# A change to a kernel

A Trainium2 kernel in raw Bass. Each change is traced through the code before it is run; then its result is given, and at the end why.

## The inputs

From the reference program:

~~~python
D_MODEL = 1024
BATCH = 1
SEQ = 256
DEPTH = 2
BRANCH_WIDTH = 512
N_BRANCHES = 3
SWA_Q_HEADS = 8
SWA_KV_HEADS = 2
SWA_GROUP = SWA_Q_HEADS // SWA_KV_HEADS
SWA_HEAD_DIM = BRANCH_WIDTH // SWA_Q_HEADS
WINDOW = 128
N_BUCKETS = 32
MAX_DISTANCE = 128
CONV_CHANNELS = BRANCH_WIDTH
CONV_WIDTH = 31
MLA_HEADS = 8
MLA_Q_RANK = 256
MLA_KV_RANK = 128
MLA_NOPE_DIM = 64
MLA_ROPE_DIM = 32
MLA_V_DIM = BRANCH_WIDTH // MLA_HEADS
ROPE_THETA = 10000.0
Q_BLOCK = 128
D_FF = 4 * D_MODEL
EPS = 1e-6
NEG_INF = -1e30
IN_SPLIT_SIZES = (
    SWA_Q_HEADS * SWA_HEAD_DIM,
    SWA_KV_HEADS * SWA_HEAD_DIM,
    SWA_KV_HEADS * SWA_HEAD_DIM,
    2 * CONV_CHANNELS,
    MLA_Q_RANK,
    MLA_KV_RANK,
    MLA_ROPE_DIM,
    N_BRANCHES * D_MODEL,
)
IN_COLS = sum(IN_SPLIT_SIZES)
IN_SPLIT_POINTS = tuple(sum(IN_SPLIT_SIZES[: i + 1]) for i in range(len(IN_SPLIT_SIZES) - 1))
DEPTH_2 = 1
GRID_W = 64
CTX_LEN = 256
H_RET = 4
RET_DK = 128
RET_DV = 128
RET_W = H_RET * RET_DV
def setup_inputs(seed=0):
    out = dict(first_inputs(seed))
    for name, value in second_inputs(seed + 1).items():
        if name != "x":
            out[name + "_2"] = value
    return out
def setup_inputs(seed=0):
    import zlib
    import numpy as np
    out = dict(_drawn_inputs(seed))
    spreads = {}
    factors = {'swa_sinks': 5.902,
     'g_q_norm': 4.025,
     'g_kv_norm': 3.303,
     'b_conv_ln': 3.579,
     'norm_mix_post_2': 4.203,
     'norm_ffn_post_2': 6.246,
     'gdn_a_log_2': 2.812,
     'ret_gn_w_2': 4.008,
     'gdn_norm_w_2': 4.677}
    for name, (base, spread) in spreads.items():
        noise = np.random.default_rng([zlib.crc32(name.encode()), seed]).standard_normal(out[name].shape)
        drawn = base * np.exp(spread * noise) if base else spread * noise
        out[name] = jnp.asarray(drawn.astype(out[name].dtype))
    for name, factor in factors.items():
        out[name] = (out[name] * factor).astype(out[name].dtype)
    return out
~~~

## The kernel

This version passes the check below. Parts that the changes do not touch are left out, as marked.

~~~python
from contextlib import ExitStack
import numpy as np
import concourse.bass as bass
import concourse.mybir as mybir
ALU = mybir.AluOpType
ACT = mybir.ActivationFunctionType
AX = mybir.AxisListType
F32 = mybir.dt.float32
I32 = mybir.dt.int32
F32R = mybir.dt.float32r
P = 128
D = 1024
T = 256
KT = D // P
LAYERS = 2
# ... lines 16 to 20 left out
FF_TILES = 32
SEG = ((0, 128), (128, 384))
CHUNK = 4096
SLOTS = 4
# ... lines 25 to 44 left out
PLACE_PAIRS = tuple((n, n + 1) for n in range(0, MAIN_RING, 2))
# ... lines 46 to 63 left out
ORDER_OF_UNITS = unit_order()
# ... lines 65 to 68 left out
        for kind, r, _, _ in unit_parts(u):
# ... lines 70 to 80 left out
def piece_places():
    users = [[] for _ in range(MAIN_RING)]
    out = {}
    def last_use(a):
# ... lines 85 to 87 left out
        return 2 * ENTRIES[n][0] + 2 + (kind == "down")
    def other(a):
        return next((sum(pair) - a for pair in PLACE_PAIRS if a in pair), None)
    for n, kind in PIECES:
        if kind == "gate":
            pair = min(PLACE_PAIRS, key=lambda p: (max(last_use(a) for a in p), p))
        if kind == "down":
            place = min(range(MAIN_RING), key=lambda a: (last_use(a), -(last_use(other(a)) if other(a) is not None else 999), a))
        else:
            place = pair[kind == "up"]
# ... lines 98 to 100 left out
PLACE_OF = piece_places()
# ... lines 102 to 128 left out
def tables():
# ... lines 130 to 150 left out
    for n in range(7):
        b = 1 << n
        pair = (i[:, None] // (2 * b)) == (i[None, :] // (2 * b))
        low = pair & ((i[:, None] // b) % 2 == 1) & ((i[None, :] // b) % 2 == 0)
# ... lines 155 to 166 left out
PAIRS = (["q0", "q1", "kv", "cq", "ckv"] + ["u0", "u1", "c_norm", "u2", "u3"]
# ... lines 168 to 170 left out
         + [f"up{i}" for i in range(16)] + [f"down{i}" for i in range(4)])
# ... lines 172 to 174 left out
def at(l, per_layer, n):
    return l * per_layer + n
def build(nc, stream, experts, params_once, params_layer, consts, positions, ctx_t, x_t, small, wt_rows, out):
    with ExitStack() as ctx:
# ... lines 179 to 182 left out
        ps = ctx.enter_context(nc.psum_tensor("ps", [P, 8, 512], F32))
        mem_at = -(-nc.sbuf_base // 32) * 32
        mem = sb("mem", [P, SLOTS * CHUNK + ARENA])
        arena = mem[:, SLOTS * CHUNK:]
        def placed(name, at_, dims, dt=F32R):
            return nc.alloc_sbuf_tensor_at(name, [P, *dims], dt, offset=mem_at + 4 * at_)
# ... lines 189 to 192 left out
        lay_all = sb("lay_all", [P, LAYERS, LP_COLS])
# ... lines 194 to 218 left out
        relu = placed("relu", SLOTS * CHUNK + 22528, [2, 512], F32)
        rot = carve(24568, KT * T // 2)
        stat = carve(25600, 2, T)
        hx = carve(26112, KT, T)
        sq_in = carve(26112, KT, T)
        ARENA_AT = SLOTS * CHUNK
# ... lines 225 to 234 stand in the diff
        def x_gained(l):
            return carve(23552 if l else 6144, KT, T)
        bias_at = -(-nc.sbuf_base // 32) * 32
        bias = sb("bias", [P, HEADS, 384])
        rope_at = -(-nc.sbuf_base // 32) * 32
# ... lines 240 to 269 left out
        landed = [sem(f"chunk_or_expert_landed_{s}") for s in range(SLOTS)]
        used = [sem(f"chunk_used_{s}") for s in range(SLOTS)]
        full = [sem(f"bank_full_{b}") for b in range(2)]
        free = [sem(f"bank_free_{b}") for b in range(2)]
# ... lines 274 to 312 left out
        s_hd = sem("hidden_ready")
        s_hh = sem("hidden_rounded")
        s_wh = sem("weights_rounded_ready")
        s_wl = sem("weights_rest_ready")
        s_wu = sem("weights_half_used")
        s_end = sem("x_ready")
# ... lines 319 to 324 left out
                ins.then_inc(self.s, 1)
                self.eng.wait_ge(self.s, self.n)
            def restart(self):
                self.eng.sem_clear(self.s)
                self.n = 0
        def bank_of(name):
# ... lines 331 to 342 stand in the diff
        LAYER_AT = MOD_CHUNKS
        MIX_AT = MOD_CHUNKS + LAYERS * LAYER_CHUNKS
        MOD_FIRST = 4
        RK, RV, GK, GV, RQ, GQ, MIX_REST = (MIX_AT + c for c in range(7))
        ORDER = [LAYER_AT + c for c in range(LAYERS * LAYER_CHUNKS)]
# ... lines 348 to 350 left out
        S_BANK, T_BANK, Y_BANK = 2, 4, 6
# ... lines 352 to 367 left out
        def copy_bias_tile(act, i):
            act.wait_ge(s_bf, i + 1)
            nc.scalar.copy(bias_tile(i), ps[:, 2 + i, :]).then_inc(s_bc, 1)
# ... lines 371 to 445 left out
        main_at = [PIECE * n for n in range(6)] + [3 * CHUNK + PIECE, SLOTS * CHUNK] + [SLOTS * CHUNK + 4872 + PIECE * n for n in range(4)]
        main_place = [placed(f"expert_main_{n}", a, [PIECE], F32) for n, a in enumerate(main_at)]
        main_pair = {p[0]: placed(f"expert_main_{p[0]}_{p[1]}", main_at[p[0]], [CHUNK], F32) for p in PLACE_PAIRS}
        spare_in = [placed(f"spare_in_{n}", SLOTS * CHUNK + 13064 + CHUNK * n, [CHUNK], F32) for n in range(2)]
        spare_out = [placed(f"spare_out_{n}", SLOTS * CHUNK + a, [PIECE], F32) for n, a in enumerate((21256, 23304))]
        xg = [mem[:, 3 * CHUNK + 1024 * n:3 * CHUNK + 1024 * (n + 1)].rearrange("p (k s) -> p k s", k=KT) for n in range(2)]
        own_slot = placed("own_slot", SLOTS * CHUNK + 2824, [16, P])
        in_unit = placed("in_unit", 3 * CHUNK + 2048, [16, 3, UNITS])
# ... lines 454 to 458 left out
        y_hi = placed("y_rounded", SLOTS * CHUNK + 2824, [D])
        y_lo = placed("y_rest", SLOTS * CHUNK + 3848, [D])
# ... lines 461 to 526 left out
        for i, (q, s) in enumerate(STEPS):
# ... lines 528 to 533 left out
            for n in range(1, 4):
                F2 += [f"U{n}_{g}{d}" for d in range(2)]
# ... lines 536 to 539 left out
                F2 += [f"W0{n}_{g}{d}" for d in range(2)] + ([f"early{3 * i + 1}"] if n == 2 else []) + [f"W1{n}_{g}{d}" for d in range(2)]
                for d in range(2):
                    F2 += ([f"XU{n}_{g}{d}"] if n < 3 else []) + [f"UX{n}_{g}{d}"]
# ... lines 543 to 554 left out
        events = {name: sem(name) for name in (
# ... lines 556 to 559 left out
            "combined", "rows_copied", "rows_stored", "silu_done", "gathered_copied", "hidden_copied", "y_by_scalar",
# ... lines 561 to 570 left out
        main_landed = landed + [sem(f"expert_landed_{n}") for n in range(SLOTS, MAIN_RING)]
        counted = [16 * (NCHUNK // SLOTS) if n < SLOTS else 0 for n in range(MAIN_RING)]
# ... lines 573 to 576 left out
        def main_wait(pe, n, *kinds):
            for kind in kinds:
                place, _, earlier = PLACE_OF[n, kind]
                pe.wait_ge(main_landed[place], counted[place] + 16 * (earlier + 1))
        def in_wait(pe, n):
            if ENTRIES[n][1] == "main":
                main_wait(pe, n, "gate", "up")
# ... lines 584 to 586 left out
        def out_wait(pe, n):
            if ENTRIES[n][1] == "main":
                main_wait(pe, n, "down")
# ... lines 590 to 600 left out
        def main_free(eng, n, kind):
# ... lines 602 to 605 left out
            if used_by == "down":
# ... lines 607 to 629 left out
        def second_tensor(pe):
            pend = [SLOTS - 1]
            chunk_at = [LAYERS * LAYER_CHUNKS]
            ones_m = ones[:, :]
            def mul(o, lhs, rhs, start, stop, **kw):
                mm = nc.tensor.matmul(o, lhs, rhs, start=start, stop=stop, **kw)
                if pend and start and not stop:
                    mm.then_inc(used[pend.pop()], 1)
                return mm
            def take():
                c = chunk_at[0]
                chunk_at[0] += 1
                pe.wait_ge(landed[c % SLOTS], 16 * (c // SLOTS + 1))
                return slot_raw[c % SLOTS][:, :]
            def spent():
                assert not pend
                pend.append((chunk_at[0] - 1) % SLOTS)
            def done(mm, name):
                mm.then_inc(full2[b2(name)], 1)
            def stats(name, src, nk, n, o=0):
                room(pe, name)
                for k in range(nk):
                    mm = mul(bank2(name)[:, o:o + n], ones_m, src(k), k == 0, k == nk - 1)
                done(mm, name)
            def mod_chunk(i):
                w = take().rearrange("p (f k n) -> p k f n", f=4, k=KT)
                room(pe, f"m{i}")
                for k in range(KT):
                    j = k % 4
                    mm = mul(bank2(f"m{i}", 4)[32 * j:32 * j + 32], csil_w[:, k, :], w[:, k], k < 4, k >= 4)
                done(mm, f"m{i}")
                spent()
            def turn_mod(name, first):
                room(pe, name)
                for i in range(first, first + 4):
                    pe.wait_ge(E_("mod_rows"), i + 1)
                    for f in range(4):
                        o = 2 * (4 * (i - first) + f)
                        mm = nc.tensor.matmul(bank2(name)[:, o:o + 2], mod_row(i)[:, f * P:(f + 1) * P], lane[:, 0:2], start=True, stop=True)
                    mm.then_inc(E_("mod_turned"), 1)
                done(nc.tensor.matmul(bank2(name)[:, 64:66], mod_row(first + 3)[:, 0:P], lane[:, 0:2], start=True, stop=True), name)
# ... lines 671 to 676 stand in the diff
            pe.wait_ge(E_("pairs_summed"), 2)
            stats("fin", lambda k: sq_x[:, k, :], 2, T)
            for i in range(1, MOD_FIRST):
                mod_chunk(i)
            pe.wait_ge(E_("pairs_summed"), 3)
            stats("xnorm", lambda k: sq2[:, k, 0:T], 2, T)
            turn_mod("mt0", 0)
            def token_tiles(nm, w, tiles):
                for t in tiles:
# ... lines 686 to 688 left out
                    for k in range(KT):
                        if nm == "rk" and t == 0 and k % 2 == 0:
                            pe.wait_ge(E_("modulated"), k // 2 + 1)
                        mm = mul(bank2(f"{nm}{t}"), hT[:, k, t * P:(t + 1) * P], w[:, k * 512:(k + 1) * 512], k == 0, k == KT - 1)
                    done(mm, f"{nm}{t}")
            def conv_features(nm):
                w = take()
                for h in range(4):
                    room(pe, f"{nm}{h}")
                    for k in range(KT):
                        mm = mul(bank2(f"{nm}{h}"), w[:, (h * KT + k) * P:(h * KT + k + 1) * P], hT[:, k, :], k == 0, k == KT - 1)
                    done(mm, f"{nm}{h}")
                spent()
            def features(names, w, rhs, nk, o=0):
                for i, name in enumerate(names):
                    room(pe, name)
                    for j in range(2):
                        for k in range(nk):
                            a = o + ((2 * i + j) * nk + k) * P
                            mm = mul(bank2(name, 2)[:, j, :], w[:, a:a + P], rhs(k), k == 0, k == nk - 1)
                    done(mm, name)
            def unit_sums(names, src, first):
                for i, name in enumerate(names):
                    pe.wait_ge(E_("unit_squares"), first + i)
# ... lines 713 to 741 left out
            for t in range(4):
                for k in range(KT):
                    mm = mul(bank2("gab")[:, 16 * t:16 * t + 16], hT[:, k, t * P:(t + 1) * P], w_small[:, 16 * k:16 * k + 16], k == 0, k == KT - 1)
# ... lines 745 to 809 left out
            def early(n):
# ... lines 811 to 814 left out
                for k in range(KT):
                    a = ((n % 4) * KT + k) * P
                    mm = mul(bank2(name)[:, 0:T], early_chunk[0][:, a:a + P], xh(k), k == 0, k == KT - 1)
# ... lines 818 to 926 left out
            def squares_part(first):
                def part(k):
                    pe.wait_ge(E_("squares"), first + k // 2)
# ... lines 930 to 941 left out
        def experts_tensor(pe):
# ... lines 943 to 964 left out
            def shared_in(t, first, last):
                main_wait(pe, 0, "gate", "up")
# ... lines 967 to 996 left out
            main_wait(pe, 0, "down")
            pe.wait_ge(E_("hidden_copied"), 2)
# ... lines 999 to 1017 left out
            def rows_of(i, j):
                _, _, first, width = unit_parts(ORDER_OF_UNITS[i])[j]
                return slice(first, first + width)
            def gate_up(i):
                pe.wait_ge(E_("gathered_copied"), 2 * i + 2)
                pe.wait_ge(E_("hidden_copied"), 2 + i)
# ... lines 1024 to 1036 left out
            def down(i):
                pe.wait_ge(E_("hidden_copied"), i + 3)
# ... lines 1039 to 1086 left out
        def second_scalar(act):
            link = Step(act, E_("scalar_step_2"))
            A = nc.scalar.activation
            for i in range(4):
                act.wait_ge(s_end, 4 * (LAYERS - 1) + i + 1)
                A(sq_x[:, 2 * i:2 * i + 2, :], xT[:, 2 * i:2 * i + 2, :], ACT.Square).then_inc(E_("squares"), 1)
            act.wait_ge(s_end, 4 * LAYERS)
            act.dma_start(c2, consts[:, CP_FIRST:]).then_inc(E_("loads2"), 16)
            act.dma_start(w_small, small).then_inc(E_("loads2"), 16)
            def copy_mod(i):
# ... lines 1097 to 1099 left out
                nc.scalar.copy(mod_row(i), bank2(f"m{i}")).then_inc(E_("mod_rows"), 1)
# ... lines 1101 to 1105 left out
            for i in range(4):
                act.wait_ge(E_("x_steps"), i + 1)
                A(sq2[:, 2 * i:2 * i + 2, 0:T], xT[:, 2 * i:2 * i + 2, :], ACT.Square).then_inc(E_("squares"), 1)
# ... lines 1109 to 1138 left out
            def conv_input(name, dst, dims):
                got(act, name)
                nc.scalar.copy(dst, bank2(name, dims)).then_inc(E_("conv_inputs"), 1)
# ... lines 1142 to 1152 left out
            for h in range(4):
                act.wait_ge(E_("convs"), h + 1)
                link(A(gkT[:, h, :], gkT[:, h, :], ACT.Silu))
                A(gkt[:, h, :, :].rearrange("p h d -> p (h d)"), gkT[:, h, :], ACT.Square).then_inc(E_("unit_squares"), 1)
# ... lines 1157 to 1159 left out
            for i in range(2):
                act.wait_ge(E_("convs"), 2 * i + 6)
                link(A(gqT[:, 2 * i:2 * i + 2, :], gqT[:, 2 * i:2 * i + 2, :], ACT.Silu))
                A(gvt[:, i, :, :].rearrange("p (a h) d -> p a (h d)", a=2), gqT[:, 2 * i:2 * i + 2, :], ACT.Square).then_inc(E_("unit_squares"), 1)
# ... lines 1164 to 1323 left out
            for i in range(4):
                got(act, f"wo{i}")
                A(sq_post[:, 2 * i:2 * i + 2, :], bank2(f"wo{i}", 2), ACT.Square, scale=0.5).then_inc(E_("squares"), 1)
            act.wait_ge(E_("mean_squares"), 12)
            A(stat3[:, 0:T], stat3[:, 0:T], ACT.Sqrt).then_inc(E_("roots"), 1)
            for i in range(4):
                act.wait_ge(E_("x_steps"), i + 5)
                A(sq_post[:, 2 * i:2 * i + 2, :], xT[:, 2 * i:2 * i + 2, :], ACT.Square).then_inc(E_("squares"), 1)
# ... lines 1332 to 1339 left out
        def experts_scalar(act, link):
# ... lines 1341 to 1343 left out
            for i in range(4):
                act.wait_ge(E_("turned"), i + 1)
                nc.scalar.copy(rows_in[1 + i // 2][:, 512 * (i % 2):512 * (i % 2) + 512], ps[:, 4 + i, :]).then_inc(E_("rows_copied"), 1)
# ... lines 1347 to 1351 left out
            def copy_hidden(dst, bank, n):
                act.wait_ge(E_("hidden_turned"), n)
                nc.scalar.copy(dst, ps[:, bank, 0:256].rearrange("p (k s) -> p k s", k=2)).then_inc(E_("hidden_copied"), 1)
            for t in range(2):
                copy_hidden(hidT[:, t, :, :], t, t + 1)
            def copy_gathered(i, half):
                act.wait_ge(E_("gathered"), 2 * i + half + 1)
                nc.scalar.copy(xg[i % 2][:, 4 * half:4 * half + 4, :], ps[:, rows_bank(i, half), :].rearrange("p (k s) -> p k s", k=4)).then_inc(E_("gathered_copied"), 1)
            for half in range(2):
                copy_gathered(0, half)
            for i in range(UNITS):
# ... lines 1363 to 1370 left out
                for half in range(2):
# ... lines 1372 to 1374 left out
                    nc.scalar.copy(y_hi[:, 512 * half:512 * half + 512], ps[:, 2 + half, :]).then_inc(E_("y_by_scalar"), 1)
# ... lines 1376 to 1390 left out
        def sync_tail(sp):
            for s in range(SLOTS):
                sp.wait_ge(used[s], NCHUNK // SLOTS + 1)
# ... lines 1394 to 1451 left out
        def second_vector(dve):
            link = Step(dve, E_("vector_step_2"))
            tt, ts, stt = nc.vector.tensor_tensor, nc.vector.tensor_scalar, nc.vector.scalar_tensor_tensor
# ... lines 1455 to 1459 left out
            def sum_pairs(sq, first):
                for i in range(1, 4):
                    dve.wait_ge(E_("squares"), first + i)
# ... lines 1463 to 1882 left out
            def hidden(dst, src, bank, weight, n):
                dve.wait_ge(E_("silu_done"), n)
                if weight is None:
                    tt(dst, src, ps[:, bank, 256:512], ALU.mult).then_inc(E_("expert_hidden_ready"), 1)
                else:
                    stt(dst, src, weight, ps[:, bank, 256:512], ALU.mult, ALU.mult).then_inc(E_("expert_hidden_ready"), 1)
# ... lines 1889 to 1966 left out
            for i in range(UNITS):
# ... lines 1968 to 1972 left out
                for half in range(2):
                    dve.wait_ge(E_("y_by_scalar"), 2 * i + half + 1)
                    o = slice(512 * half, 512 * half + 512)
                    tt(y_lo[:, o], ps[:, 2 + half, :], y_hi[:, o].bitcast(F32), ALU.subtract).then_inc(E_("y_by_vector"), 1)
# ... lines 1977 to 1991 left out
        def _(sp):
# ... lines 1993 to 2000 left out
            for i, chunk in enumerate(ORDER):
                if i == 0:
                    continue
                sp.wait_ge(used[i % SLOTS], i // SLOTS + 1)
                sp.dma_start(slot_raw[i % SLOTS][:, :], stream[chunk]).then_inc(landed[i % SLOTS], 16)
# ... lines 2006 to 2010 left out
        def _(pool):
            spare_loads(pool)
        @block.tensor
        def _(pe):
# ... lines 2015 to 2018 left out
            def mul(o, lhs, rhs, start, stop):
                mm = nc.tensor.matmul(o, lhs, rhs, start=start, stop=stop)
                if pending and start and not stop:
                    mm.then_inc(used[pending.pop()], 1)
                return mm
# ... lines 2024 to 2027 left out
            for l in range(LAYERS):
# ... lines 2029 to 2033 left out
                def done(mm, name, chunk=None):
                    mm.then_inc(full[bank_of(name)], 1)
# ... lines 2036 to 2075 left out
                for i in range(4):
                    if i == 2:
                        pe.wait_ge(s_cq, at(l, 3, 2))
                        wait_free(pe, "c_norm", l)
                        for k in range(2):
                            nc.tensor.matmul(pair("c_norm")[:, 0, :], ones_m, csq[:, k, :], start=(k == 0), stop=(k == 1))
                        done(nc.tensor.matmul(pair("c_norm")[:, 1, :], ones_m, csq[:, 2, :], start=True, stop=True), "c_norm")
# ... lines 2083 to 2101 left out
                for t in range(2):
                    wait_free(pe, f"vup{t}", l)
                    done(nc.tensor.matmul(ps[:, bank_of(f"vup{t}"), :], ckvT[:, 0, t * P:(t + 1) * P],
                                          slot_raw[2][:, 3328:3840], start=True, stop=True), f"vup{t}")
                spent(2)
                def scores(n):
# ... lines 2108 to 2121 left out
                    for t, (a, e) in enumerate(SEG):
                        mm = nc.tensor.matmul(ps[:, S_BANK + n % 2, a:e], q[:, t * P:(t + 1) * P], k[:, 0:e - a], start=True, stop=True)
# ... lines 2124 to 2172 left out
                def conv_mean():
                    pe.wait_ge(s_cv, at(l, 1, 1))
                    wait_free(pe, "conv_mean", l)
                    for k in range(4):
                        mm = mul(pair("conv_mean")[:, 0, :], ones_m, conv[:, k, :], k == 0, k == 3)
                    done(mm, "conv_mean")
                def conv_var():
                    pe.wait_ge(s_cc, at(l, 1, 1))
                    wait_free(pe, "conv_var", l)
                    for k in range(4):
                        mm = mul(pair("conv_var")[:, 0, :], ones_m, upad[:, k, 0:T], k == 0, k == 3)
# ... lines 2184 to 2203 left out
                for i in range(4):
                    c = 14 + i // 2
                    if i % 2 == 0:
                        wait_chunk(pe, l, c)
                    wait_free(pe, f"out{i}", l)
                    for j in range(2):
                        mm = tiles(f"out{i}", c, (i % 2 * 2 + j) * 1024, P, lambda k: merged[:, k, :], KT, j)
# ... lines 2211 to 2227 stand in the diff
                        wait_chunk(pe, l, c)
                    wait_free(pe, f"up{i}", l)
                    for j in range(2):
                        for k in range(KT):
# ... lines 2232 to 2238 stand in the diff
                        spent(c)
                    if i == 3:
                        pe.wait_ge(s_ss, at(l, 2, 2))
                        for k in range(2):
                            mm = mul(ps[:, SUM_BANK, 0:T], ones_m, sq_mlp[:, k, :], k == 0, k == 1)
                        mm.then_inc(s_st, 1)
                for i in range(4):
                    wait_free(pe, f"down{i}", l)
                    for j in range(2):
                        c = 24 + 2 * i + j
# ... lines 2249 to 2257 stand in the diff
            second_tensor(pe)
        def gate_conv(act, l):
            act.wait_ge(s_cv, at(l, 1, 1))
            act.wait_ge(s_cl, at(l, 2, 1))
            nc.scalar.activation(upad[:, :, 0:T], conv[:, :, :], ACT.Square).then_inc(s_cc, 1)
# ... lines 2263 to 2270 left out
        def _(act):
            link = Step(act, a_chain)
            for l in range(LAYERS):
# ... lines 2274 to 2277 left out
                for i in range(4):
                    if l:
                        act.wait_ge(s_end, 4 * (l - 1) + i + 1)
# ... lines 2281 to 2285 left out
                for i in range(4):
                    nc.scalar.activation(sq_in[:, 2 * i:2 * i + 2, :], xT[:, 2 * i:2 * i + 2, :], ACT.Square).then_inc(s_sq, 1)
# ... lines 2288 to 2294 left out
                nc.scalar.copy(kv[:, :, :], pair("kv")).then_inc(free[bank_of("kv")], 1)
# ... lines 2296 to 2299 left out
                nc.scalar.activation(csq[:, 0:2, :], pair("cq"), ACT.Square).then_inc(s_cq, 1)
                nc.scalar.copy(cqT[:, :, :], pair("cq")).then_inc(free[bank_of("cq")], 1)
                wait_full(act, "ckv", l)
                nc.scalar.activation(csq[:, 2, :], pair("ckv")[:, 0, :], ACT.Square).then_inc(s_cq, 1)
                nc.scalar.copy(ckvT[:, 0, :], pair("ckv")[:, 0, :])
                link(nc.scalar.copy(ckvT[64:96, 1, :], pair("ckv")[64:96, 1, :]))
                act.sem_inc(free[bank_of("ckv")], 1)
# ... lines 2307 to 2310 left out
                for i in range(4):
# ... lines 2312 to 2317 left out
                    nc.scalar.activation(tanh_g[:, i % 2, :], pair(f"u{i}")[:, 1, :], ACT.Tanh, scale=0.5).then_inc(s_tg, 1)
# ... lines 2319 to 2323 left out
                for i in range(4):
                    wait_full(act, f"qup{i}", l)
                    link(nc.scalar.copy(qcat[0:96, 2 * i:2 * i + 2, :], pair(f"qup{i}")[0:96]))
                    act.sem_inc(free[bank_of(f"qup{i}")], 1)
                    act.sem_inc(s_up, 1)
                for i in range(2):
                    wait_full(act, f"kup{i}", l)
                    for j in range(2):
                        z = nc.scalar.copy(kcat[0:64, 4 * i + j:4 * i + j + 3:2, :], pair(f"kup{i}")[64 * j:64 * j + 64])
                    link(z)
                    act.sem_inc(free[bank_of(f"kup{i}")], 1)
                    act.sem_inc(s_up, 2)
                for t in range(2):
                    wait_full(act, f"vup{t}", l)
                    link(nc.scalar.copy(vm[:, t, :], ps[:, bank_of(f"vup{t}"), :]))
                    act.sem_inc(free[bank_of(f"vup{t}")], 1)
                    act.sem_inc(s_up, 1)
                gate_at = [0]
                def gate_tanh():
# ... lines 2343 to 2345 left out
                    if g == 11:
                        nc.scalar.activation(gates[:, 2 * g:2 * g + 2, :], pair(f"gate{g}"), ACT.Tanh, scale=0.5).then_inc(free[bank_of(f"gate{g}")], 1)
                    else:
                        nc.scalar.activation(gates[:, 2 * g:2 * g + 2, :], pair(f"gate{g}"), ACT.Tanh, scale=0.5).then_inc(free[bank_of(f"gate{g}")], 1)
# ... lines 2350 to 2357 left out
                def copy_turned(n):
# ... lines 2359 to 2361 left out
                    nc.scalar.copy(pT[:, n % 4, :], ps[:, T_BANK + n % 2, 0:384]).then_inc(s_pt, 1)
                def copy_y(m):
                    act.wait_ge(s_pv, at(l, 16, 2 * m + 2))
                    y = m if m < 4 else 4 + m
                    nc.scalar.copy(yT[:, y, :], ps[:, Y_BANK + m % 2, 0:T]).then_inc(s_y, 1)
# ... lines 2367 to 2379 left out
                def round_half(n):
                    c = 16 + n // 2
                    wait_chunk(act, l, c)
                    if n >= 3:
                        act.wait_ge(s_wu, at(l, 31, n - 2))
                    nc.scalar.copy(w_hi[:, n % 3, :], slot_raw[c % SLOTS][:, (n % 2) * 2048:(n % 2) * 2048 + 2048]).then_inc(s_wh, 1)
# ... lines 2386 to 2388 left out
                for i in range(4):
                    wait_read(act, f"out{i}", l)
                    for k in (2 * i, 2 * i + 1):
                        z = nc.scalar.activation(hm_hi[:, k, :], xT[:, k, :], ACT.Identity, scale=L_(l, "g_mlp", k))
                    z.then_inc(s_hh, 1)
# ... lines 2394 to 2408 stand in the diff
                        nc.scalar.activation(ctx_sq[:, :, :], ctxT, ACT.Square).then_inc(E_("squares"), 1)
                link.restart()
            second_scalar(act)
        @block.vector
        def _(dve):
            link = Step(dve, v_chain)
            tt, ts, stt = nc.vector.tensor_tensor, nc.vector.tensor_scalar, nc.vector.scalar_tensor_tensor
# ... lines 2416 to 2422 left out
            def bias_masks():
# ... lines 2424 to 2428 left out
                tt(delta[:, 8:256], vec[:, rel0 + 8:rel0 + 256], vec[:, rel0:rel0 + 248], ALU.subtract)
# ... lines 2430 to 2436 left out
                link(stt(thr_of[:, :], lane[:, 0:1], -1e30, thr_of[:, :], ALU.mult, ALU.add))
                tt(picked[:, :, :], delta[:, :].rearrange("p (b h) -> p h b", h=HEADS),
                   lane[:, :].rearrange("p (o b) -> p o b", o=1).broadcast_to([P, HEADS, N_BUCKETS]), ALU.mult)
                link(ts(own_q[:, :, :], own_q[:, :, :], thr_of[:, 0:1], None, ALU.subtract))
# ... lines 2441 to 2453 left out
            def angles():
# ... lines 2455 to 2461 left out
                for n in range(2):
# ... lines 2463 to 2467 left out
                    link(stt(R, K, -c1, A, ALU.mult, ALU.add))
                    link(stt(R, K, -c2, R, ALU.mult, ALU.add))
                    link(stt(R, K, -c3, R, ALU.mult, ALU.add))
# ... lines 2471 to 2476 left out
            for l in range(LAYERS):
                ts(half_w[:, :], lay_all[:, l, LP["w_dw"]:LP["w_dw"] + 4 * CONV_W], 0.5, None, ALU.mult)
                def over_tokens(n):
                    return stat[:, 0, :].rearrange("p (o t) -> p o t", o=1).broadcast_to([P, n, T])
# ... lines 2481 to 2483 left out
                def q_scaled(i):
                    wait_full(dve, f"q{i}", l)
                    tt(qT[:, 2 * i:2 * i + 2, :], pair(f"q{i}"), over_tokens(2), ALU.mult).then_inc(free[bank_of(f"q{i}")], 1)
# ... lines 2487 to 2494 left out
                for k in (0, 4):
                    z = tt(hx[:, k:k + 4, :], x_gained(l)[:, k:k + 4, :], over_tokens(4), ALU.mult)
# ... lines 2497 to 2504 left out
                def glu(i):
                    dve.wait_ge(s_tg, at(l, 4, i + 1))
                    stt(upad[:, i, CONV_W - 1:], tanh_g[:, i % 2, :], 1.0, pair(f"u{i}")[:, 0, :], ALU.add, ALU.mult).then_inc(free[bank_of(f"u{i}")], 1)
# ... lines 2508 to 2511 left out
                ts(stat[:, 0, :], pair("c_norm")[:, 0, :], 1.0 / 256, EPS, ALU.mult, ALU.add)
                link(ts(stat[:, 1, :], pair("c_norm")[:, 1, :], 1.0 / 128, EPS, ALU.mult, ALU.add))
                dve.sem_inc(free[bank_of("c_norm")], 1)
                nc.vector.reciprocal(stat[:, :, :], stat[:, :, :]).then_inc(s_var, 1)
                dve.wait_ge(s_std, at(l, 3, 2))
                for k in range(2):
                    stt(cqT[:, k, :], cqT[:, k, :], L_(l, "g_q", k), stat[:, 0, :], ALU.mult, ALU.mult)
                stt(ckvT[:, 0, :], ckvT[:, 0, :], L_(l, "g_kv", 0), stat[:, 1, :], ALU.mult, ALU.mult).then_inc(s_cn, 1)
# ... lines 2520 to 2544 left out
                def conv_steps(n):
                    for k, w in taps[tap_at[0]:tap_at[0] + n]:
# ... lines 2547 to 2550 left out
                        else:
                            z = stt(conv[:, k, :], u, tap, conv[:, k, :], ALU.mult, ALU.add)
# ... lines 2553 to 2555 left out
                def soften(n):
# ... lines 2557 to 2566 left out
                    link(stt(p_, ps[:, S_BANK + n % 2, 0:384], float(scale), m, ALU.mult, ALU.add))
# ... lines 2568 to 2592 left out
                def conv_centre():
                    wait_full(dve, "conv_mean", l)
                    link(ts(stat[:, 0, :], pair("conv_mean")[:, 0, :], 1.0 / 512, None, ALU.mult))
                    dve.sem_inc(free[bank_of("conv_mean")], 1)
                    for k in range(4):
                        z = tt(conv[:, k, :], conv[:, k, :], stat[:, 0, :], ALU.subtract)
                    z.then_inc(s_cl, 1)
                def conv_scale():
                    wait_full(dve, "conv_var", l)
                    link(ts(stat[:, 0, :], pair("conv_var")[:, 0, :], 1.0 / 512, EPS, ALU.mult, ALU.add))
                    dve.sem_inc(free[bank_of("conv_var")], 1)
# ... lines 2604 to 2608 left out
                for b in range(3):
                    n = (0, 2, 1)[b]
                    for i in range(4):
# ... lines 2612 to 2616 left out
                        if b == 0:
                            stt(merged[:, 2 * i:2 * i + 2, :], g, 1.0, pair(name), ALU.add, ALU.mult).then_inc(free[bank_of(name)], 1)
# ... lines 2619 to 2622 left out
                        else:
                            stt(g, g, 1.0, pair(name), ALU.add, ALU.mult).then_inc(free[bank_of(name)], 1)
# ... lines 2625 to 2627 left out
                def rest_half(n):
# ... lines 2629 to 2631 left out
                    tt(slot_lo[c % SLOTS][:, o], slot_raw[c % SLOTS][:, o], w_hi[:, n % 3, :].bitcast(F32), ALU.subtract).then_inc(s_wl, 1)
                for i in range(4):
                    wait_full(dve, f"out{i}", l)
                    xs = xT[:, 2 * i:2 * i + 2, :]
                    stt(xs, pair(f"out{i}"), 0.5, xs, ALU.mult, ALU.add).then_inc(free[bank_of(f"out{i}")], 1)
# ... lines 2637 to 2651 stand in the diff
                        for n in (4, 2):
                            link(tt(sq_mlp[:, 0:n, :], sq_mlp[:, 0:n, :], sq_mlp[:, n:2 * n, :], ALU.add))
                        dve.sem_inc(s_ss, 1)
# ... lines 2655 to 2660 stand in the diff
                    if l == LAYERS - 1 and n == 23:
                        dve.wait_ge(E_("squares"), 1)
                        link(tt(ctx_sums, ctx_sq[:, 0:4, :], ctx_sq[:, 4:8, :], ALU.add))
                        link(tt(ctx_sums[:, 0:2, :], ctx_sums[:, 0:2, :], ctx_sums[:, 2:4, :], ALU.add))
                        dve.sem_inc(E_("pairs_summed"), 1)
                    i = (n - 21) // 4
                    if n in (21, 25, 29, 33):
# ... lines 2668 to 2675 stand in the diff
            second_vector(dve)
def _tiles(w, cols):
    k = w.shape[0] // P
    return w[:, cols].reshape(k, P, -1).transpose(1, 0, 2).reshape(P, -1)
def _chunks(parts):
    out, cur, n = [], [], 0
    for a in parts:
# ... lines 2683 to 2691 left out
def _features(w, first, count, width=P):
    return [_tiles(w, np.arange(first + i * width, first + (i + 1) * width)) for i in range(count)]
def _layer_stream(w_in, w_q_up, w_kv_up, w_branch, w_out, w_up, w_down):
    r = np.arange
    parts = [_tiles(w_in, np.concatenate([r(64 * j, 64 * j + 64), r(64 * (j + 4), 64 * (j + 4) + 64)])) for j in range(4)]
    parts += _features(w_in, 512, 1) + _features(w_in, 640, 1) + _features(w_in, 1792, 2)
# ... lines 2698 to 2704 left out
    rest = _features(w_in, 2208, 24)
    for n in (0, 2, 1):
        rest += _features(w_branch[n], 0, 8)
    rest += _features(w_out, 0, 8) + _features(w_up, 0, 32) + _features(w_down, 0, 8)
    return np.concatenate([_chunks(parts), _chunks(c2), _chunks(u), _chunks(rest)])
def _mix_stream(w_in, w_ret, w_gdn, w_o):
    r = np.arange
    S = 2064
    parts = [_tiles(w_in, r(0, 512)), _tiles(w_in, r(512, 1024))]
    parts += _features(w_in, 1024, 8)
    rest = [_tiles(w_in, r(S, S + 512))]
    rest += _features(w_in, S + 1024, 4) + _features(w_in, S + 512, 4) + _features(w_in, S + 1536, 4)
    rest += _features(w_in, S + 2048, 16)
    rest += _features(w_ret, 0, 8) + _features(w_gdn, 0, 8) + _features(w_o, 0, 8)
    return np.concatenate([_chunks(parts), _chunks(rest)])
# ... lines 2720 to 2723 left out
def arrays_of(i):
    a = {k: np.asarray(v) for k, v in i.items()}
    stream = [_chunks(_features(a["w_mod_2"][0], 0, 48))]
    for l in range(LAYERS):
# ... lines 2728 to 2731 left out
    assert stream.shape[0] == MOD_CHUNKS + LAYERS * LAYER_CHUNKS + MIX_CHUNKS, stream.shape
    gate = np.concatenate([a["w_gate_2"][0], a["w_sh_gate_2"]])
    up = np.concatenate([a["w_up_2"][0], a["w_sh_up_2"]])
    down = np.concatenate([a["w_down_2"][0], a["w_sh_down_2"]])
    n = EXPERTS + 1
    gu = np.stack([gate, up], 1).reshape(n, 2, 8, P, 2, P).transpose(0, 3, 1, 4, 2, 5).reshape(n, P, CHUNK)
    dn = down.reshape(n, 2, P, 8, P).transpose(0, 2, 3, 1, 4).reshape(n, P, 2048)
    experts = np.concatenate([gu, dn], 2)
    lay = np.zeros((P, LAYERS, LP_COLS), np.float32)
    for l in range(LAYERS):
# ... lines 2742 to 2777 left out
~~~

## The check

Each version is built for the chip and then run in the instruction-level simulator with its race detector on. The run must end, and the outputs must be finite and agree with the reference within bounds. A version can fail by a data race, a semaphore race, a deadlock, NaN or inf, wrong values, a read of memory that it has not written, or a refusal by the build. The simulator fills memory that was never written with NaN and refuses most reads of bytes that still belong to an earlier tile.

## Change 1, to the kernel above

~~~diff
--- before.py
+++ after.py
@@ -225,10 +225,10 @@
         slot_raw = [placed(f"slot_{n}", CHUNK * n, [CHUNK], F32) for n in range(SLOTS)]
         slot_lo = [placed(f"slot_{n}_rest", CHUNK * n, [CHUNK]) for n in range(SLOTS)]
         w_hi = placed("weights_rounded", ARENA_AT + 16384, [3, CHUNK // 2])
-        hm_hi = placed("h_mlp_rounded", ARENA_AT + 26112, [KT, T])
-        hm_lo = placed("h_mlp_rest", ARENA_AT + 23552, [KT, T])
-        ff_hi = placed("ff_rounded", ARENA_AT, [FF_TILES, T])
-        ff_lo = placed("ff_rest", ARENA_AT + 8192, [FF_TILES, T])
+        hm = placed("h_mlp_rest_and_rounded", ARENA_AT + 23552, [2, 2560])[:, :, 0:KT * T].rearrange("p o (k t) -> p o k t", k=KT)
+        hm_lo, hm_hi = hm[:, 0], hm[:, 1]
+        ff = placed("ff_rest_and_rounded", ARENA_AT, [2, FF_TILES, T])
+        ff_lo, ff_hi = ff[:, 0], ff[:, 1]
         sq_mlp = carve(14336, KT, T)
         SUM_BANK = 6
         ctx_sq = carve(26112, KT, T)
@@ -331,12 +331,23 @@
             return PAIR_AT[name] % 2
         def pair(name):
             return ps[:, bank_of(name), :].rearrange("p (h t) -> p h t", h=2)
+        def parts(name):
+            b = bank_of(name)
+            v = ps[:, b:b + 3:2, :].rearrange("p j (o t) -> p j o t", o=2)
+            return v[:, :, 0, :], v[:, :, 1, :]
         def wait_free(eng, name, l):
             eng.wait_ge(free[bank_of(name)], at(l, BANK_PAIRS, PAIR_AT[name] // 2 + 1))
         def wait_read(eng, name, l):
             eng.wait_ge(free[bank_of(name)], at(l, BANK_PAIRS, PAIR_AT[name] // 2 + 2))
         def wait_full(eng, name, l):
             eng.wait_ge(full[bank_of(name)], at(l, BANK_PAIRS, PAIR_AT[name] // 2 + 1))
+        HIDDEN_COPIES = 4 + 2 * 16 + 3
+        def hidden_copied(l, i):
+            return at(l, HIDDEN_COPIES, 4 + (2 * i + 1 if i < 16 else 17 + i))
+        def hidden_rounded(l, i):
+            return at(l, HIDDEN_COPIES, 4 + 2 * i + 2)
+        def rest_ready(l, i):
+            return at(l, 32, min(2 * i + 3, 32))
         def wait_chunk(pe, l, c):
             pe.wait_ge(landed[c % SLOTS], at(l, 16 * LAYER_CHUNKS // SLOTS, 16 * (c // SLOTS + 1)))
         NCHUNK = MOD_CHUNKS + LAYERS * LAYER_CHUNKS + MIX_CHUNKS
@@ -671,6 +682,7 @@
             for name in ("down2", "down3"):
                 pe.sem_inc(full2[b2(name)], 1)
             pe.wait_ge(s_csil, 1)
+            wait_read(pe, "down2", LAYERS - 1)
             mod_chunk(0)
             pe.wait_ge(E_("pairs_summed"), 1)
             stats("cnorm", lambda k: ctx_sums[:, k, :], 2, T)
@@ -2211,17 +2223,19 @@
                     done(mm, f"out{i}")
                     if i % 2 == 1:
                         spent(c)
-                def three(o, n, k, lo, x_hi, x_lo, start, stop, first):
+                def three(name, j, n, k, lo, x, start, stop, first):
                     pe.wait_ge(s_wl, at(l, 32, n + 1))
                     hi = w_hi[:, n % 3, k * P:(k + 1) * P]
-                    if first:
-                        mul(o, hi, x_hi, start, False)
-                    else:
-                        nc.tensor.matmul(o, hi, x_hi, start=start, stop=False)
-                    mm = nc.tensor.matmul(o, hi, x_lo, start=False, stop=False)
                     if first and n:
-                        mm.then_inc(s_wu, 1)
-                    return nc.tensor.matmul(o, lo, x_hi, start=False, stop=stop)
+                        pe.sem_inc(s_wu, 1)
+                    if name == "down3":
+                        o, (x_lo, x_hi) = pair(name)[:, j, :], (x[:, 0, :], x[:, 1, :])
+                        nc.tensor.matmul(o, hi, x_lo, start=False, stop=False) if not start else mul(o, hi, x_lo, True, False)
+                        nc.tensor.matmul(o, hi, x_hi, start=False, stop=False)
+                        return nc.tensor.matmul(o, lo, x_hi, start=False, stop=stop)
+                    bank = ps[:, bank_of(name) + 2 * j, :]
+                    mul(bank, hi, x, start, False)
+                    return nc.tensor.matmul(bank[:, T:2 * T], lo, x[:, 1, :], start=False, stop=stop)
                 for i in range(16):
                     c = 16 + i // 2
                     if i % 2 == 0:
@@ -2232,7 +2246,7 @@
                             if i == 0 and j == 0:
                                 pe.wait_ge(s_h, at(l, 5, 2 + k // 2))
                             o = (i % 2 * 2 + j) * 1024 + k * P
-                            mm = three(pair(f"up{i}")[:, j, :], i, j * KT + k, slot_lo[c % SLOTS][:, o:o + P], hm_hi[:, k, :], hm_lo[:, k, :],
+                            mm = three(f"up{i}", j, i, j * KT + k, slot_lo[c % SLOTS][:, o:o + P], hm[:, :, k, :],
                                        k == 0, k == KT - 1, j == 0 and k == 0)
                     done(mm, f"up{i}")
                     if i % 2 == 1:
@@ -2249,9 +2263,9 @@
                         wait_chunk(pe, l, c)
                         for k in range(FF_TILES):
                             if i == 0 and j == 0 and k % 2 == 0:
-                                pe.wait_ge(s_hd, at(l, 16, k // 2 + 1))
-                            mm = three(pair(f"down{i}")[:, j, :], 16 + 4 * i + 2 * j + k // 16, k % 16, slot_lo[c % SLOTS][:, k * P:(k + 1) * P],
-                                       ff_hi[:, k, :], ff_lo[:, k, :], k == 0, k == FF_TILES - 1, k % 16 == 0)
+                                pe.wait_ge(s_hd, rest_ready(l, k // 2))
+                            mm = three(f"down{i}", j, 16 + 4 * i + 2 * j + k // 16, k % 16, slot_lo[c % SLOTS][:, k * P:(k + 1) * P],
+                                       ff[:, :, k, :], k == 0, k == FF_TILES - 1, k % 16 == 0)
                         if j == 1:
                             done(mm, f"down{i}")
                         spent(c)
@@ -2394,15 +2408,25 @@
                 nc.scalar.activation(sq_mlp[:, :, :], xT[:, :, :], ACT.Square).then_inc(s_sq, 1)
                 if l == LAYERS - 1:
                     act.dma_start(ctxT, ctx_t).then_inc(E_("loads2"), 16)
+                def copy_rest(name, i):
+                    wait_full(act, name, l)
+                    rest, _ = parts(name)
+                    nc.scalar.copy(relu[:, i % 2, :].rearrange("p (h t) -> p h t", h=2), rest).then_inc(s_hh, 1)
                 for i in range(16):
-                    wait_full(act, f"up{i}", l)
                     if i >= 2:
-                        act.wait_ge(s_hd, at(l, 16, i - 1))
-                    nc.scalar.activation(relu[:, i % 2, :], ps[:, bank_of(f"up{i}"), :], ACT.Relu).then_inc(free[bank_of(f"up{i}")], 1)
-                    wait_read(act, f"up{i}", l)
-                    nc.scalar.activation(ff_hi[:, 2 * i:2 * i + 2, :], relu[:, i % 2, :].rearrange("p (h t) -> p h t", h=2), ACT.Square).then_inc(s_hh, 1)
+                        act.wait_ge(s_hd, rest_ready(l, i - 2))
+                    copy_rest(f"up{i}", i)
                     round_half(i + 3)
+                    act.wait_ge(s_hd, at(l, 32, 2 * i if i else 1))
+                    nc.scalar.copy(ff_hi[:, 2 * i:2 * i + 2, :], relu[:, i % 2, :].rearrange("p (h t) -> p h t", h=2)).then_inc(s_hh, 1)
                 for n in range(19, 32):
+                    if n in (22, 26, 30):
+                        i = (n - 22) // 4
+                        if i < 2:
+                            act.wait_ge(s_hd, rest_ready(l, 14 + i))
+                        else:
+                            act.wait_ge(s_end, at(l, 4, i - 1))
+                        copy_rest(f"down{i}", i)
                     round_half(n)
                     if l == LAYERS - 1 and n == 21:
                         act.wait_ge(E_("loads2"), 16)
@@ -2637,15 +2661,22 @@
                     if i < 3:
                         rest_half(i)
                     wait_read(dve, f"out{i}", l)
-                    dve.wait_ge(s_hh, at(l, 20, i + 1))
+                    dve.wait_ge(s_hh, at(l, HIDDEN_COPIES, i + 1))
                     for k in (2 * i, 2 * i + 1):
                         z = stt(hm_lo[:, k, :], xT[:, k, :], L_(l, "g_mlp", k), hm_hi[:, k, :].bitcast(F32), ALU.mult, ALU.subtract)
                     z.then_inc(s_h, 1)
+                def rest_hidden(i):
+                    dve.wait_ge(s_hh, hidden_rounded(l, i))
+                    r = relu[:, i % 2, :].rearrange("p (h t) -> p h t", h=2)
+                    tt(ff_lo[:, 2 * i:2 * i + 2, :], r, ff_hi[:, 2 * i:2 * i + 2, :].bitcast(F32), ALU.subtract).then_inc(s_hd, 1)
                 for i in range(16):
-                    dve.wait_ge(s_hh, at(l, 20, 4 + i + 1))
                     r = relu[:, i % 2, :].rearrange("p (h t) -> p h t", h=2)
-                    link(tt(r, r, r, ALU.mult))
-                    tt(ff_lo[:, 2 * i:2 * i + 2, :], r, ff_hi[:, 2 * i:2 * i + 2, :].bitcast(F32), ALU.subtract).then_inc(s_hd, 1)
+                    dve.wait_ge(s_hh, hidden_copied(l, i))
+                    tt(r, r, parts(f"up{i}")[1], ALU.add).then_inc(free[bank_of(f"up{i}")], 1)
+                    wait_read(dve, f"up{i}", l)
+                    stt(r, r, 0.0, r, ALU.max, ALU.mult).then_inc(s_hd, 1)
+                    if i:
+                        rest_hidden(i - 1)
                     rest_half(i + 3)
                     if i == 1:
                         dve.wait_ge(s_sq, at(l, 9, 9))
@@ -2655,6 +2686,7 @@
                     if i == 5:
                         mean_square(2)
                         link(nc.vector.reciprocal(stat[:, 0, :], stat[:, 0, :]))
+                rest_hidden(15)
                 for n in range(19, 34):
                     if n < 32:
                         rest_half(n)
@@ -2668,8 +2700,14 @@
                         wait_full(dve, f"down{i}", l)
                         xs = xT[:, 2 * i:2 * i + 2, :]
                         y = relu[:, i % 2, :].rearrange("p (h t) -> p h t", h=2)
-                        tt(y, pair(f"down{i}"), over_tokens(2), ALU.mult).then_inc(free[bank_of(f"down{i}")], 1)
-                        wait_read(dve, f"down{i}", l)
+                        if i < 3:
+                            dve.wait_ge(s_hh, hidden_copied(l, 16 + i))
+                            tt(y, y, parts(f"down{i}")[1], ALU.add).then_inc(free[bank_of(f"down{i}")], 1)
+                            wait_read(dve, f"down{i}", l)
+                            link(tt(y, y, over_tokens(2), ALU.mult))
+                        else:
+                            tt(y, pair(f"down{i}"), over_tokens(2), ALU.mult).then_inc(free[bank_of(f"down{i}")], 1)
+                            wait_read(dve, f"down{i}", l)
                         tt(xs, xs, y, ALU.add).then_inc(s_end, 1)
                 dve.wait_ge(s_end, at(l, 4, 4))
                 link.restart()
~~~

### Trace

1. Hunks in order.
- hm_lo/hm_hi become halves of `hm` at ARENA+23552. ff_lo moves to 0 and ff_hi to 8192.
- `parts` views PSUM banks b and b+2. New count helpers cover s_hh (39 per layer) and s_hd (32 per layer).
- `wait_read(pe, "down2", ...)` is added before `mod_chunk(0)`.
- `three` uses one 512-column matmul, and s_wu moves from `mm.then_inc` to `pe.sem_inc`.
- The up and down calls pass names and stacked operands; PE waits on `rest_ready`.
- ACT copies the rest part into relu, rounds after DVE, and copies for down0 to down2.
- DVE adds the main part, squares, subtracts for ff_lo, and combines down0 to down2.

2. Layout. `hm` has pitch 2560: row 0 is 23552..25600 and row 1 starts at 26112, the old two addresses. The skipped 512 words include `stat`, which the view omits. `ff` row 0 is 0..8192 and row 1 is 8192..16384. `sq_mlp` at 14336 now lies under ff_hi tiles 24..31. Does ACT overwrite it early? Tile 24 is written at i=12, after `wait_full(up12)`; the PE sum over sq_mlp is issued at i=3 and DVE folds at i=1. Closed by that full wait.

3. Arithmetic. With x = [lo, hi], the wide matmul fills columns 0..256 with hi·x_lo and 256..512 with hi·x_hi. The third product adds to 256..512. The start clears only its own bank, and j=1 uses bank+2. ACT copies columns 0..256 and DVE adds columns 256..512. `stt(r, r, 0.0, r, max, mult)` gives the squared relu. Each DVE instruction has one PSUM input. down3 keeps its pair in one bank; its j=1 start clears bits after the j=0 sum is complete. Values agree. The output is a 2-D 512-column slice while the moving operand is [P,2,256]; the element counts match, and the printed lines show no rule on rank.

4. s_hh counts. Four out increments come first; then up i gives copy 4+2i+1 and rounding 4+2i+2. For i=0 these are 5 and 6, for i=7 19 and 20, for i=15 35 and 36. down0..2 give 37, 38, 39, and `17+i` with i=16 gives 4+33=37. The total is 4+32+3=39. Counts hold.

5. s_hd counts. DVE order is sq0, sq1, rest0, sq2, rest1, ..., sq15, rest14, rest15. sq0 is 1, sq1 is 2, rest0 is 3, sq7 is 14, rest7 is 17, sq15 is 30, rest14 is 31, rest15 is 32. ACT waits 2i (1 at i=0) and PE waits min(2i+3, 32). All match.

6. Relu reuse and cycles. copy_rest(i) waits for rest(i-2), which itself followed ACT's read of that slot. down0 and down1 wait for rest14 and rest15; down2 waits s_end 1. At n=22 ACT waits for full(down0), which needs halves 16..19; ACT has already rounded up to 21 and DVE has formed 19..21 before its own wait at n=21. At n=26 halves 20..23 are ready, and at n=30 halves 24..27 are. No cycle appears.

7. PSUM banks b+2. up i+2 waits for `free` of up i, now raised by DVE's addition, the last read, following ACT's read through s_hh. down3's wait_free covers down1. down2's bank+2 is covered at the second program by the new `wait_read`. SUM_BANK is 6, apart from banks 0..3. Closed.

8. `used` accounting. `mul` pops pending only with start true and stop false. After `spent`, the next start pops once; later starts find the list empty. The release still follows all matmuls of the old chunk in order.

9. s_wu. The old code raised it from the hi·x_lo matmul of half n; the new code has `if first and n: pe.sem_inc(s_wu, 1)`. The Trainium skill's PSUM page says a sequencer-only instruction waits only for earlier instructions to be dispatched, so such an increment is no completion signal; one attached to an engine instruction is. The kernel's ACT and DVE follow this: `link(...)` comes before `act.sem_inc(free[...])` and before `dve.sem_inc(s_ss, 1)`. No such wait precedes this PE increment.

10. Does another wait cover the w_hi slots? During ups, `round_half(i+3)` overwrites slot i%3 after `copy_rest(up i)` waited for full(up i), which the last matmul of half i raises. For i=0 this is half 3 over half 0, and for i=15 half 18 over half 15. Those close despite s_wu.

11. The down stage. `round_half(19)` writes `w_hi[:, 1, :]`, where half 16 sits (16%3=1). Its waits are the chunk load and s_wu ≥ 17. PE's 17th increment comes at the start of half 17, after `wait_ge(s_wl, 18)`. DVE reached s_wl 18 from rest_half(17), which does not depend on the matmuls of half 16. Those matmuls may be queued when the sequencer increments. ACT's last full wait was up15, half 15. So nothing orders ACT's write of slot 1 against PE's final reads of half 16. The same holds at n=20 and 21; at n=22 the full(down0) wait covers half 19, then n=23..25 are open again.

12. Could the s_hd waits order it? They cover ff production before down0 and no completion of half 16. The chunk wait for c=25 needs `used` of chunk 21, finished during ups. Neither closes the gap.

13. Counts, layout, PSUM banks and values hold. The remaining fault is s_wu, first met at round_half(19) of layer 0: a write of w_hi against matmul reads that only a sequencer increment separates. The forecast is a data race on SBUF; the doubt is whether the simulator orders a PE `sem_inc` behind earlier matmuls.

Verdict before the run: it fails with a data race (chance of passing: 35 in 100).

### Result

The version failed with a data race.

~~~text
RaceCondition: Single-core race (core 0)
WRITE(weights_rounded_58) without proper synchronization with prior op READ(weights_rounded_58) which is PE instruction #1206, but this WRITE is only synchronized with PE instructions through #1205.
Prior Instruction I-5566 :  PE Matmult out=[dt.float32@ps_set:[[4096, 128], [1, 512]]] in=[dt.float32r@ff_rest_and_rounded_60_set:[[16384, 128], [8192, 2], [1, 256]], dt.float32r@weights_rounded_58_set+2048:[[6144, 128], [1, 128]]] start_tensor_calc=True stop_tensor_calc=False tile_size=(128, 128) tile_position=(0, 0)  update:S[chunk_used_3]++1
Current Instruction I-14257 : ACT TensorCopy wait:S[weights_half_used]>=17 out=[dt.float32r@weights_rounded_58_set+2048:[[6144, 128], [1, 2048]]] in=[dt.float32@slot_1_51_set+2048:[[4096, 128], [1, 2048]]]  update:S[weights_rounded_ready]++1
~~~

## Trying a fix

Steps 11 and 13 found it: `round_half(19)`, `WRITE(weights_rounded_58)` at +2048, passed `weights_half_used` >= 17, yet covers PE only through #1205. Read #1206, half 16's first matmul, stays uncovered. `pe.sem_inc(s_wu, 1)` is at fault; the increment belongs on a matmul in both branches.

~~~diff
--- before.py
+++ after.py
@@ -2227,14 +2227,16 @@
                     pe.wait_ge(s_wl, at(l, 32, n + 1))
                     hi = w_hi[:, n % 3, k * P:(k + 1) * P]
-                    if first and n:
-                        pe.sem_inc(s_wu, 1)
                     if name == "down3":
                         o, (x_lo, x_hi) = pair(name)[:, j, :], (x[:, 0, :], x[:, 1, :])
                         nc.tensor.matmul(o, hi, x_lo, start=False, stop=False) if not start else mul(o, hi, x_lo, True, False)
                         nc.tensor.matmul(o, hi, x_hi, start=False, stop=False)
-                        return nc.tensor.matmul(o, lo, x_hi, start=False, stop=stop)
-                    bank = ps[:, bank_of(name) + 2 * j, :]
-                    mul(bank, hi, x, start, False)
-                    return nc.tensor.matmul(bank[:, T:2 * T], lo, x[:, 1, :], start=False, stop=stop)
+                        mm = nc.tensor.matmul(o, lo, x_hi, start=False, stop=stop)
+                    else:
+                        bank = ps[:, bank_of(name) + 2 * j, :]
+                        mul(bank, hi, x, start, False)
+                        mm = nc.tensor.matmul(bank[:, T:2 * T], lo, x[:, 1, :], start=False, stop=stop)
+                    if first and n:
+                        mm.then_inc(s_wu, 1)
+                    return mm
                 for i in range(16):
                     c = 16 + i // 2
~~~

Increment n now fires when the first `lo` matmul of half n completes, so every matmul of half n-1 is finished. The count stays 31 per layer. `mul` puts `used` on another instruction, and `done` falls on the last k, never on a `first` one, so no matmul gains two increments. Half n needs no later half, so no cycle arises. The remaining risk is a hidden fault in the down combination or the handover to the second program. Chance of passing: 84 in 100.

The patched version passed the check.

The run confirms that completion of a matmul of half n, in both branches of `three`, is enough order for the reuse of `w_hi`, and that counts, values and the handover pass in the simulator; the patched version was not run on a chip. It cures the fault and keeps the wide matmul. It orders slightly more than the reuse needs: `round_half(n)` needs the end of half n-3, yet waits through the first `lo` matmul of half n-2.

## Why change 1 failed

The rule is the one that step 9 takes from the Trainium skill's PSUM page: a sequencer-only increment waits for dispatch, not completion. MATMULs complete in order, so an increment carried by a matmul of half n-2 attests half n-3. Before the change the hi·x_lo matmul carried it. On a chip the bare increment could also rise while matmuls of the old half are still queued, so the overwrite could do harm there too.

The trace in hindsight. Step 9, with step 11, decided it, and both hold. Recounted: s_hh 37 for down0, s_hd 32 for the last rest, and `sq_mlp` under ff_hi tiles 24..31 all hold. Step 11's list is short: 27, 28, 29 and 31 are as open as 23..25, since the full waits at 22, 26 and 30 cover only those rounds. The failing run settles the last doubt: the checker did not order the `sem_inc` behind earlier matmuls. The patched version's pass shows that the wide matmul, with its 512-column output and [2, 256] operand, and the banks b and b+2 are accepted with right values. Step 8 leaned on the left-out body of `spent`, and step 7 on the left-out `PAIR_AT`.

To carry over. When a change moves an increment from a matmul or another engine instruction to a standalone `sem_inc`, check for each waiter whether another wait proves that the earlier instructions completed, and check every stage of the loop, since full-bank waits may cover one stage and not the next.
